# A change to a kernel

A Trainium2 kernel in Tile. Each change is traced through the code before it is run; then its result is given, and at the end why.

## The inputs

From the reference program:

~~~python
D_MODEL = 1024
BATCH = 1
SEQ = 1024
DEPTH = 1
GRID_W = 64
CTX_LEN = 256
MLSTM_HEADS = 4
MLSTM_DH = 128
MLSTM_W = MLSTM_HEADS * MLSTM_DH
MLSTM_CHUNK = 64
QK_CONV = 3
N_GATES = 4 * MLSTM_HEADS
ATTN_HEADS = 8
KV_HEADS = 2
ATTN_DH = 64
ATTN_W = ATTN_HEADS * ATTN_DH
KV_W = KV_HEADS * ATTN_DH
GQA_GROUP = ATTN_HEADS // KV_HEADS
WINDOW = 128
ATTN_BLOCK = 128
ROPE_BASE = 10000.0
ROPE_AXIS_PAIRS = ATTN_DH // 4
MIX_W = MLSTM_W + ATTN_W
IN_SPLITS = (2 * MLSTM_W, 3 * MLSTM_W, 4 * MLSTM_W, 4 * MLSTM_W + N_GATES,
             4 * MLSTM_W + N_GATES + ATTN_W, 4 * MLSTM_W + N_GATES + ATTN_W + KV_W)
IN_COLS = 4 * MLSTM_W + N_GATES + ATTN_W + 2 * KV_W
D_FF = 2816
FFN_CONV = 3
EPS = 1e-6
kernel_name = 'hymba_mlstm_swa_convglu_dit'
_drawn_inputs = setup_inputs
def setup_inputs(seed: int = 0) -> dict:
    key = jax.random.key(seed)
    ks = jax.random.split(key, 20)
    nrm = lambda k, shape, s: jax.random.normal(k, shape, jnp.float32) * s
    f_bias = jnp.linspace(3.0, 6.0, MLSTM_HEADS, dtype=jnp.float32)
    zero_h = jnp.zeros((MLSTM_HEADS,), jnp.float32)
    gate_base = jnp.stack([zero_h, f_bias, zero_h, f_bias]).reshape(-1)
    return {
        'x': nrm(ks[0], (BATCH, SEQ, D_MODEL), 1.0),
        'c': nrm(ks[1], (BATCH, D_MODEL), 1.0),
        'ctx': nrm(ks[2], (BATCH, CTX_LEN, D_MODEL), 1.0),
        'c_ctx': nrm(ks[3], (D_MODEL,), 1.0),
        'w_ada': nrm(ks[4], (DEPTH, D_MODEL, 6 * D_MODEL), 0.5 * D_MODEL ** -0.5),
        'b_ada': nrm(ks[5], (DEPTH, 6 * D_MODEL), 0.02),
        'norm_mix': 1.0 + nrm(ks[6], (DEPTH, D_MODEL), 0.02),
        'norm_ffn': 1.0 + nrm(ks[7], (DEPTH, D_MODEL), 0.02),
        'w_in': nrm(ks[8], (DEPTH, D_MODEL, IN_COLS), D_MODEL ** -0.5),
        'gate_b': gate_base[None, :] + nrm(ks[9], (DEPTH, N_GATES), 0.1),
        'qk_conv_w': nrm(ks[10], (DEPTH, QK_CONV, 2 * MLSTM_W), QK_CONV ** -0.5),
        'qk_conv_b': nrm(ks[11], (DEPTH, 2 * MLSTM_W), 0.02),
        'mlstm_norm': 1.0 + nrm(ks[12], (DEPTH, MLSTM_W), 0.02),
        'attn_sink': nrm(ks[13], (DEPTH, ATTN_HEADS), 0.5),
        'w_out': nrm(ks[14], (DEPTH, MIX_W, D_MODEL), MIX_W ** -0.5),
        'w_up': nrm(ks[15], (DEPTH, D_MODEL, 2 * D_FF), D_MODEL ** -0.5),
        'ffn_conv_w': nrm(ks[16], (DEPTH, FFN_CONV, D_FF), FFN_CONV ** -0.5),
        'ffn_conv_b': nrm(ks[17], (DEPTH, D_FF), 0.02),
        'w_down': nrm(ks[18], (DEPTH, D_FF, D_MODEL), D_FF ** -0.5),
        'final_norm': 1.0 + nrm(ks[19], (D_MODEL,), 0.02),
    }
def setup_inputs(seed=0):
    import zlib
    import numpy as np
    out = dict(_drawn_inputs(seed))
    spreads = {}
    factors = {'ctx': 3.172,
     'norm_mix': 8.0,
     'norm_ffn': 8.0,
     'qk_conv_b': 173.944,
     'mlstm_norm': 32.398,
     'attn_sink': 8.0,
     'ffn_conv_b': 23.414,
     'final_norm': 22.655}
    for name, (base, spread) in spreads.items():
        noise = np.random.default_rng([zlib.crc32(name.encode()), seed]).standard_normal(out[name].shape)
        drawn = base * np.exp(spread * noise) if base else spread * noise
        out[name] = jnp.asarray(drawn.astype(out[name].dtype))
    for name, factor in factors.items():
        out[name] = (out[name] * factor).astype(out[name].dtype)
    return out
~~~

## The kernel

This version passes the check below. Parts that the changes do not touch are left out, as marked.

~~~python
from contextlib import ExitStack
import numpy as np
import concourse.bass as bass
import concourse.tile as tile
from concourse import mybir
F32 = mybir.dt.float32
F32R = mybir.dt.float32r
BF16 = mybir.dt.bfloat16
AF = mybir.ActivationFunctionType
ALU = mybir.AluOpType
AX = mybir.AxisListType
PSUM = bass.MemoryType.PSUM
DRAM = bass.MemoryType.DRAM
P = 128
D = 1024
KT = D // P
SEQ = 1024
CTX = 256
NL = SEQ // P
NC = CTX // P
NCH = NL + NC
H = 4
DH = 128
AH = 8
KVH = 2
ADH = 64
FF = 2816
NF = FF // P
KD = NF // 2
EPS = 1e-6
BIG = 1e30
XW = 272
PB = 6
RATE = 1.4
RATE3 = 0.37
QB = 2
GC = (-1, 1, 3, 5)
NA = 1
LAG = 2
LW3 = 12
FN = 7
TN = 5
SA = 2
LW = 5
WBS = (4, 4, 5, 6)
HB = 5
XB = 6
# ... lines 48 to 54 stand in the diff
               ("qkc", 32), ("ffc", 4 * NF)):
    SP[_n] = (_o, _o + _w)
    _o += _w
NSP = _o
RW = {}
_o = 0
for _n, _w in (("gain", 512), ("gate_b", 16), ("sink", 8), ("fnorm", 1024)):
    RW[_n] = (_o, _o + _w)
    _o += _w
NRW = _o
def build(tc, I, out, dbg=None):
    nc = tc.nc
    dbg = dbg or {}
    V, S, G, T = nc.vector, nc.scalar, nc.gpsimd, nc.tensor
    top = ExitStack()
    cp = top.enter_context(tc.tile_pool(name="cp", bufs=1))
    ident = cp.tile([P, P], F32, name="ident")
    identr = cp.tile([P, P], F32R, name="identr")
    identb = cp.tile([P, P], BF16, name="identb")
    ones = cp.tile([P, P], F32, name="ones")
    amask = cp.tile([P, 2, P], BF16, name="amask")
    nsink = cp.tile([P, AH], F32, name="nsink")
    sp = cp.tile([P, NSP], F32, name="sp")
    ada2 = cp.tile([P, 32], F32, name="ada2")
    scc = cp.tile([P, KT], F32, name="scc")
    eps_t = cp.tile([P, 1], F32, name="eps_t")
    cp.tile([P, 24], F32, name="pad")
    def spc(n, i=0, w=1):
        a = SP[n][0] + i
        return sp[:, a:a + w]
    def rwc(n, i=0, w=None):
        a, b = RW[n]
        return rw[:, a + i:(b if w is None else a + i + w)]
    nc.sync.dma_start(sp[:], I["sp"])
    nc.sync.dma_start(ident[:], I["cst"][:, 0])
    def dump(name, ap):
        if name in dbg:
            nc.sync.dma_start(dbg[name], ap)
    kvp = top.enter_context(tc.tile_pool(name="kvp", bufs=1, space=DRAM))
    kv_d = kvp.tile([NCH, P, 2 * P], F32, name="kv_d")
    q_d = kvp.tile([NL, P, AH, P], F32, name="q_d")
    row_d = kvp.tile([32, P], F32, name="row_d")
    x2_d = [kvp.tile([P, D], F32, name=f"x2_d{b}") for b in range(NL)]
    act_d = {(n, j): kvp.tile([P, 512], F32, name=f"act_{n}_{j}") for n in ("a11", "a12", "a22", "s1", "s2", "s3", "s4")
             for j in range(KD)}
    rstk = ExitStack()
    rp = rstk.enter_context(tc.tile_pool(name="rp", bufs=1, side="right"))
    ym = rp.tile([P, NL, 512], F32, name="ym")
    p1 = ExitStack()
    hps = [p1.enter_context(tc.tile_pool(name=f"hp{n}", bufs=1)) for n in range(2)]
    hl_ = lambda n: [hps[n].tile([P, KT, 512], F32R, name=f"hl{n}{i}", tag=f"hl{n}{i}") for i in range(2)]
    hl = [hl_(0)]
    cstk = ExitStack()
    sr = cstk.enter_context(tc.tile_pool(name="sr", bufs=2, side="right"))
    hcp = cstk.enter_context(tc.tile_pool(name="hcp", bufs=1, side="right"))
    hc = [hcp.tile([P, KT, CTX], F32R, name=f"hc{i}") for i in range(2)]
    def hsl(part, kt, c):
        if c < NC:
            return hc[part][:, kt, c * P:(c + 1) * P]
        c -= NC
        return hl[c // 4][part][:, kt, c % 4 * P:(c % 4 + 1) * P]
    st = p1.enter_context(tc.tile_pool(name="st", bufs=2))
    def load_split(src, w, rawf=None, split=True, alloc=True):
        room = lambda: [st.tile([P, KT, XW], F32R, name=n, tag=n)[:].rearrange("p a b -> p (a b)")[:, :KT * w]
                        .rearrange("p (k f) -> p k f", k=KT) for n in ("wh", "wl")]
        hi, lo = room() if alloc else (None, None)
        raws = {}
        def load(q):
            raws[q] = rawf() if rawf else sr.tile([P, 4, XW], F32, name="wr", tag="wr")
            nc.sync.dma_start(raws[q][:, :, :w], src[:, 4 * q:4 * q + 4, :])
        def cut(q):
            ks, raw = slice(4 * q, 4 * q + 4), raws[q]
            S.copy(hi[:, ks, :w], raw[:, :, :w])
            V.tensor_tensor(out=lo[:, ks, :w], in0=raw[:, :, :w], in1=hi[:, ks, :w].bitcast(F32), op=ALU.subtract)
        if split:
            for q in range(2):
                load(q)
                cut(q)
            return hi, lo
        for q in range(2):
            load(q)
        def rest():
# ... lines 137 to 139 left out
            for q in range(2):
                cut(q)
            return hi, lo
        return rest
    pdk, pkk, plk, pa_ = (ExitStack() for _ in range(4))
    pd = pdk.enter_context(tc.tile_pool(name="pd", bufs=2, space=PSUM, side="right"))
# ... lines 146 to 152 left out
    rope = xp.tile([P, 2, NL, ADH], F32, name="rope", bufs=1)
    p0 = ExitStack()
# ... lines 155 to 171 left out
    V.tensor_reduce(out=sel[:], in_=ident[:].rearrange("p (g v) -> p v g", g=4)[:, 0:2], axis=AX.X, op=ALU.add)
    V.tensor_copy(scc[:], sc[:].rearrange("p (k j) -> p k j", j=2)[:, :, 0])
    xis, pts = {}, {}
    def x_load(c):
        xis[c] = xin.tile([P, D], F32, name="xi", tag="xi")
        src = I["ctx"][c * P:(c + 1) * P, :] if c < NC else I["x"][(c - NC) * P:(c - NC + 1) * P, :]
        nc.sync.dma_start(xis[c][:], src)
# ... lines 179 to 184 left out
    def x_trans(c):
        xi = xis.pop(c)
# ... lines 187 to 191 left out
    def x_evac(c):
        for q, e in enumerate((S.copy, V.tensor_copy)):
            e(xT[:, 4 * q:4 * q + 4, c * P:(c + 1) * P], pts.pop((c, q))[:])
# ... lines 195 to 197 left out
    def ada_load(n, q, cut=1):
# ... lines 199 to 205 left out
        w = 4 // cut
        for i in range(cut):
# ... lines 208 to 211 left out
    def ada_mm(n, q):
# ... lines 213 to 216 left out
        pa, wa = pas[n], wps.pop((n, q))
# ... lines 218 to 234 left out
    def modulate(half, grp, ks=range(4)):
        t0, w, j, dst = ((0, 256, 1, hc), (256, 512, 0, hl[0]), (768, 512, 0, hl[-1]))[grp]
# ... lines 237 to 239 left out
        for kt in kts:
            hhs[kt] = ym[:, 3 + hn[0] % HB, :w]
            hn[0] += 1
            eng = V if kt % 4 in MV[grp] else G
            eng.tensor_scalar(out=hhs[kt], in0=xT[:, kt, t0:t0 + w], scalar1=modG[:, kt, j:j + 1],
                              scalar2=modS[:, kt, j:j + 1], op0=ALU.mult, op1=ALU.add)
        for kt in kts:
# ... lines 247 to 250 left out
    def mm3(ps, st_hi, st_lo, mv_hi, mv_lo, first, last):
        T.matmul(ps, st_hi, mv_hi, start=first, stop=False)
        T.matmul(ps, st_hi, mv_lo, start=False, stop=False)
        T.matmul(ps, st_lo, mv_hi, start=False, stop=last)
# ... lines 255 to 260 left out
        for kt in kts:
            mm3(px[:, :XW], hsl(0, kt, c), hsl(1, kt, c), wX[0][:, kt, :], wX[1][:, kt, :], kt == 0, kt == KT - 1)
    def px_out(c):
        px = pxs.pop(c)
# ... lines 265 to 268 left out
        else:
# ... lines 270 to 273 left out
            for i in range(2):
                G.tensor_tensor(out=ta[:, i].rearrange("p (h e) -> p h e", h=KVH),
# ... lines 276 to 279 left out
            G.tensor_tensor(out=kvv[:, :, 0], in0=tv[:, 0, :, 0], in1=tv[:, 1, :, 1], op=ALU.subtract)
            G.tensor_tensor(out=kvv[:, :, 1], in0=tv[:, 1, :, 0], in1=tv[:, 0, :, 1], op=ALU.add)
        nc.sync.dma_start(kv_d[c], kv[:])
    K0, K1 = range(4), range(4, 8)
    with tc.manual_schedule(engines={mybir.EngineType.PE, mybir.EngineType.DVE, mybir.EngineType.Activation,
                                     mybir.EngineType.Pool}):
        with tc.manual_schedule(engines={mybir.EngineType.SP}):
# ... lines 287 to 324 left out
            hl.append(hl_(1))
# ... lines 326 to 360 left out
    p0.close()
    mstk = ExitStack()
# ... lines 363 to 365 left out
    astk = ExitStack()
# ... lines 367 to 380 left out
    gi, gfl, gw, gd = g80("gi"), g80("gfl"), g80("gw"), g80("gd")
    mh, ml = g80("mh", F32R), g80("ml")
    mhf = mh[:].bitcast(F32)
    def gate_chain():
# ... lines 385 to 437 left out
        V.tensor_tensor(out=fl(gw), in0=fl(a_), in1=fl(me), op=ALU.subtract)
        S.activation(fl(gw), fl(gw), AF.Exp)
        V.tensor_scalar(out=fl(gw), in0=fl(gw), scalar1=float(DH) ** -0.5, scalar2=None, op0=ALU.mult)
# ... lines 441 to 443 left out
    def conv(dst, ps, w, cb):
        S.activation(dst, ps[:, :w], AF.Identity, bias=spc("qkc", cb + 3), scale=spc("qkc", cb + 1))
        V.scalar_tensor_tensor(out=dst[:, 1:w], in0=ps[:, 0:w - 1], scalar=spc("qkc", cb), in1=dst[:, 1:w],
                               op0=ALU.mult, op1=ALU.add)
        V.scalar_tensor_tensor(out=dst[:, 0:w - 1], in0=ps[:, 1:w], scalar=spc("qkc", cb + 2), in1=dst[:, 0:w - 1],
                               op0=ALU.mult, op1=ALU.add)
    def silu(dst, ps, w):
        S.activation(ps[:, :w], dst, AF.Tanh)
        V.scalar_tensor_tensor(out=dst, in0=ps[:, :w], scalar=1.0, in1=dst, op0=ALU.add, op1=ALU.mult)
# ... lines 453 to 456 left out
    def dense(h, wkq, wvo, kT, qT, va):
        def kq(which):
# ... lines 459 to 471 left out
            for kt in range(KT):
                for (sw, part) in parts:
                    for n in range(2):
                        T.matmul(pp[:, 512 * n:512 * n + 512], wkq[sw][:, kt, cs],
                                 hl[n][part][:, kt, :], start=kt == 0 and sw + part == 0, stop=kt == KT - 1 and part == 1)
# ... lines 477 to 481 left out
            later.append((dst, pp, SEQ))
        def vo(b):
# ... lines 484 to 490 left out
            marks.append(V.tensor_copy(ym[:, b, h * DH:(h + 1) * DH], pv[:, DH:2 * DH]).ins)
            while later:
                silu(*later.pop())
# ... lines 494 to 498 left out
        for kt in range(KT):
# ... lines 500 to 505 left out
        silu(*later.pop())
# ... lines 507 to 512 left out
        for b in range(1, NL):
# ... lines 514 to 521 left out
    def mlstm(h, kT, qT, va):
        cbk = tp.tile([P, NL, DH + 1], F32, name="cbk", tag="cbk", bufs=1)
        kwf = tp.tile([P, NCH - 1, DH], F32, name="kwf", tag="kwf", bufs=1)
        hid = tp.tile([P, NL, DH], F32, name="hid", tag="hid", bufs=1)
        hss = tp.tile([P, NL], F32, name="hss", tag="hss")
# ... lines 527 to 530 left out
        def tr(c):
# ... lines 532 to 534 left out
            if c != NC:
                kwb = tp.tile([P, DH], F32, name="kwb", tag="kwb", bufs=3)
                kins[0] = S.activation(kwb[:], pn[:, 0:P], AF.Copy, scale=g1(gw, 1, c)).ins
            if c < NCH - 1:
                V.tensor_scalar(out=kwf[:, c], in0=pn[:, 0:P], scalar1=g1(gw, 0, c), scalar2=None, op0=ALU.mult)
# ... lines 540 to 542 left out
        ahead.append(tr(order[1][1]))
        yield
        prev = None
        for i, c in enumerate(order[1][:-1]):
            pn, kwb = ahead.pop(0)
            if i + 2 < NCH - 1:
                ahead.append(tr(order[1][i + 2]))
            elif i + 2 == NCH - 1:
# ... lines 551 to 554 left out
            elif c == 0:
                nx = cbk[:, NL - 1]
            else:
                nx = cbk[:, c - NC - 1]
            if prev is None:
# ... lines 560 to 564 left out
            if i == FN and fins:
                with tc.issue_after(kins[0]):
                    fins.pop()()
            if i == TN:
                with tc.issue_after(kins[0]):
                    S.activation(yv, yv, AF.Tanh, scale=0.5)
                G.tensor_scalar(out=yv, in0=yv, scalar1=1.0, scalar2=1.0, op0=ALU.add, op1=ALU.mult)
                G.tensor_tensor(out=yv, in0=yv, in1=rwc("gain", h * DH, DH).unsqueeze(1).broadcast_to([P, NL, DH]),
# ... lines 573 to 575 left out
        def step(c, ps):
            T.matmul(ps, kwf[:, c], va[:, c], start=True, stop=True)
            nx = tp.tile([P, E1], F32, name="cst", tag="cst")
            if cf[0] is None:
                V.tensor_copy(nx[:], ps)
            else:
                V.scalar_tensor_tensor(out=nx[:], in0=cf[0], scalar=g1(gd, 0, c), in1=ps, op0=ALU.mult, op1=ALU.add)
            cf[0] = nx[:]
        def first(c):
            b = c - NC
            dm = tp.tile([P, 4, P], F32R, name="dm", tag="dm")
            for d in range(2):
                G.tensor_scalar(out=dm[:, d], in0=ident[:], scalar1=mhf[:, d, c, h:h + 1], scalar2=1.0, op0=ALU.mult, op1=ALU.mult)
                G.tensor_scalar(out=dm[:, 2 + d], in0=ident[:], scalar1=g1(ml, d, c), scalar2=1.0, op0=ALU.mult, op1=ALU.mult)
# ... lines 590 to 601 left out
        def second(c, ee):
# ... lines 603 to 610 left out
            if c < NCH - 1:
                step(c, pj[:, 2 * E1:3 * E1])
# ... lines 613 to 624 left out
        for c in range(NC):
            pn = pl.tile([P, 512], F32, name="pn", tag="l")
            step(c, pn[:, 0:E1])
# ... lines 628 to 636 left out
        def finish():
            S.activation(hss[:], hss[:], AF.Sqrt, bias=eps_t[:], scale=1.0 / DH)
            V.reciprocal(hss[:], hss[:])
            for b in range(NL):
                V.scalar_tensor_tensor(out=yv[:, b], in0=hid[:, b], scalar=hss[:, b:b + 1], in1=yv[:, b],
                                       op0=ALU.mult, op1=ALU.mult)
        if h < H - 1:
            fins.append(finish)
# ... lines 645 to 650 left out
        for kt in range(KT):
# ... lines 652 to 664 left out
    def ada_next():
        if ada_todo:
            g = ada_second(ada_todo.pop(0))
            next(g)
            if ada_prev:
                next(ada_prev.pop())
            ada_prev.append(g)
        elif ada_prev:
            next(ada_prev.pop())
# ... lines 674 to 687 left out
    def qproj(i, b):
        px = pd.tile([P, 512], F32, name="px", tag="d")
        for kt in range(KT):
# ... lines 691 to 694 left out
        if i == 0:
            zs.append(pq.tile([P, 2, 2 * P], F32, name="z", tag="p_", bufs=PB, padded_shape=[P, 2, 320]))
# ... lines 697 to 701 left out
        G.tensor_tensor(out=ta[:].rearrange("p (h e) -> p h e", h=4), in0=q4, in1=rp_(1), op=ALU.mult)
# ... lines 703 to 705 left out
        G.tensor_tensor(out=qv[:, :, 0], in0=qv[:, :, 0], in1=tv[:, :, 1], op=ALU.subtract)
        G.tensor_tensor(out=qv[:, :, 1], in0=qv[:, :, 1], in1=tv[:, :, 0], op=ALU.add)
# ... lines 708 to 719 left out
    def load_wo(kt, eng, pool, tag=None):
# ... lines 721 to 723 left out
        hi, lo = (w4(F32R, "wo4") if tag else pool.tile([P, D], F32R, name=f"wo{n}{kt}") for n in "hl")
# ... lines 725 to 741 left out
    def push(g):
        next(g)
        qpend.append(g)
        if len(qpend) > LAG:
            next(qpend.pop(0), 0)
    qseq = [(i, b) for h_ in range(2) for i in range(2) for b in range(4 * h_, 4 * h_ + 4)]
    def qgen():
        for t, (i, b) in enumerate(qseq):
# ... lines 750 to 752 left out
            for _ in range(-(-len(kgens) // max(2 * NL - 1 - t, 1))):
                push(kgens.pop(0))
            if loads:
                loads.pop(0)()
            if t == 2 * NL - 2:
# ... lines 758 to 773 left out
    for h in range(H):
        if h + 1 < H:
            wkq = load_split(I["w_h"][h + 1, 0], 256)
            late = lambda: wvo.append(load_split(I["w_h"][h + 1, 1], 256))
        else:
            wq = [load_split(I["w_q"][0], 256)]
            late = lambda: wq.append(load_split(I["w_q"][1], 256, lambda: pq.tile([P, 4, 256], F32, name="wr", tag="rga")))
            while ada_todo or ada_prev:
# ... lines 782 to 788 left out
            cstk.close()
            astk.close()
            pq = rstk.enter_context(tc.tile_pool(name="pq", bufs=1, side="right"))
# ... lines 792 to 795 left out
        with tc.manual_schedule(engines={mybir.EngineType.PE}):
            rate = RATE if nh else RATE3
            for n, _ in enumerate(mlstm(h, *cur)):
# ... lines 799 to 803 left out
                if n in (0, 9, 18):
                    with tc.issue_after(marks[-1]) if h == 0 else ExitStack():
                        ada_next()
                debt += rate * (1 + (n == 0))
                while debt > 0:
                    w = next(dn, None)
                    if w is None:
                        break
                    debt -= w
            if nh is None:
                mstk.close()
                plk.close()
# ... lines 816 to 818 left out
                wm = rstk.enter_context(tc.tile_pool(name="wm", bufs=1, side="right"))
# ... lines 820 to 823 left out
                loads += [lambda: load_vv(0), lambda: load_vv(1), lambda: wos.append(load_wo(0, V, wm))]
# ... lines 825 to 830 left out
    p1.close()
    p2 = ExitStack()
# ... lines 833 to 835 left out
    pb_ = ExitStack()
    t3 = pb_.enter_context(tc.tile_pool(name="t3", bufs=2, reuse_waits="tile"))
    xs = {}
    lastk = ExitStack()
# ... lines 840 to 843 left out
    def wout_m(b):
# ... lines 845 to 856 left out
        for n in range(2):
# ... lines 858 to 864 left out
            if n == 1:
                nc.sync.dma_start(x2_d[b][:], xb[:])
            yield
    def wout_f(b):
# ... lines 869 to 873 left out
        nc.sync.dma_start(xb[:], x2_d[b][:])
# ... lines 875 to 878 left out
        for n in range(2):
# ... lines 880 to 885 left out
            if n == 1:
                nc.sync.dma_start(x2_d[b][:], xb[:])
            yield
    class Pair:
        def __init__(self, b, g, r):
            self.b, self.g, self.r = b, g, r
            self.lb, self.hb = max(b - 1, 0), min(b + 1, NL - 1)
# ... lines 893 to 898 left out
        def S(self, j):
# ... lines 900 to 909 left out
            if b > 0:
                T.matmul(band[:, 0:P], identb[:], amask[:, 0], start=False, stop=b == NL - 1)
            if b < NL - 1:
                T.matmul(band[:, (nb - 1) * P:nb * P], identb[:], amask[:, 1], start=False, stop=True)
            self.sv[j] = sps[:, 256:256 + self.nk]
        def mxo(self, j):
            V.tensor_reduce(out=self.nm[:, j:j + 1], in_=self.sv[j], axis=AX.X, op=ALU.max, negate=True)
# ... lines 917 to 922 left out
        def nrm(self):
# ... lines 924 to 928 left out
            for j in range(2):
                w = slice(0, self.nk)
                G.tensor_scalar(out=self.p[j][:, w], in0=self.p[j][:, w], scalar1=self.ss[:, j:j + 1],
# ... lines 932 to 971 left out
    wos += [load_wo(k, (G, V)[k % 2], lw, "w4") for k in range(1, 4)]
# ... lines 973 to 978 left out
    pdk.close()
    pSs = [(pk, "pp"), (pa_.enter_context(tc.tile_pool(name="pS", bufs=1, space=PSUM, side="right")), "s")]
    pairs = [(b, g, r) for b in range(NL) for g in range(KVH) for r in range(2)]
    live = {}
    fill = [wout_m(b) for b in range(1, NL)] + [wout_f(b) for b in range(NA)]
    rate = (13 * 7 + 12 * NA) / (8.0 * (len(pairs) + 2))
    null = type("N", (), {"__getattr__": lambda s, n: (lambda *a: None)})()
    for t in range(len(pairs) + 2):
        blk, sub = divmod(t, 4)
        if sub == 0 and blk < NL:
            if blk + 1 < NL:
                lq = load_q(blk + 1)
            for kt in range(4, 8):
                if WBS[kt - 4] == blk:
                    with tc.issue_after(lq):
                        wos.append(load_wo(kt, G, wop))
        def slot(k=1.0):
            global_debt[0] += rate * k
            while fill and global_debt[0] >= 1.0:
# ... lines 998 to 1000 left out
                except StopIteration:
                    fill.pop(0)
# ... lines 1003 to 1006 left out
        A = live.get(t, null)
        B = live.get(t - 1, null)
        C = live.get(t - 2, null)
# ... lines 1010 to 1038 left out
        live.pop(t - 2, None)
# ... lines 1040 to 1042 left out
    pa_.close()
    lastk.close()
    pkk.close()
    rstk.close()
    rst2 = ExitStack()
    eW = top.enter_context(tc.tile_pool(name="eW", bufs=1, side="right", reuse_waits="tile"))
    hbp = rst2.enter_context(tc.tile_pool(name="hbp", bufs=1, side="right", reuse_waits="tile"))
    hB = [hbp.tile([P, 7, 4, 512], F32R, name=f"hB{i}") for i in range(2)]
    tbk = ExitStack()
    tbp = tbk.enter_context(tc.tile_pool(name="tbp", bufs=1, side="right", reuse_waits="tile"))
    B11, B21, B22, T1, T2, T3, T4 = range(7)
    def split2(hi, lo, src):
        S.copy(hi, src)
        V.tensor_tensor(out=lo, in0=src, in1=hi.bitcast(F32), op=ALU.subtract)
    er = eW.tile([P, 2, 512], F32, name="er")
    e0 = [eW.tile([P, 2, 512], F32R, name=f"e0{n}") for n in "hl"]
    nc.sync.dma_start(er[:], I["w_up"][0, :, 0:2].rearrange("p q k f -> p q (k f)"))
    split2(e0[0][:], e0[1][:], er[:])
    flat = lambda a: a[:].rearrange("p a b -> p (a b)")
    pu = ExitStack()
    pA = pu.enter_context(tc.tile_pool(name="pA", bufs=2, space=PSUM, reuse_waits="tile"))
    pTk = ExitStack()
    pT = pTk.enter_context(tc.tile_pool(name="pT2", bufs=4, space=PSUM, reuse_waits="tile"))
    pOk = ExitStack()
    pO = pOk.enter_context(tc.tile_pool(name="pO2", bufs=2, space=PSUM, reuse_waits="tile"))
    ys, hns, rs, pts, raws, tbs = ({} for _ in range(6))
    sub = lambda e, o, x, y: e.tensor_tensor(out=o, in0=x, in1=y, op=ALU.subtract)
    yslice = lambda b: yTa[:, :, b * P:(b + 1) * P]
    def ysplit_h(b, eng=G):
        ys[b] = [t3.tile([P, 4, P], F32R, name=f"y{n}", tag=f"y{n}", bufs=3 if n == "h" else 2) for n in "hl"]
        eng.copy(ys[b][0][:], yslice(b)) if eng is S else eng.tensor_copy(ys[b][0][:], yslice(b))
    def ysplit_l(b):
        sub(V, ys[b][1][:], yslice(b), ys[b][0][:].bitcast(F32))
    def load_x(b):
        xs[b] = t3.tile([P, D], F32, name="x2", tag="x2")[:]
        nc.sync.dma_start(xs[b], x2_d[b][:])
# ... lines 1079 to 1082 left out
        for kt in range(4):
# ... lines 1084 to 1106 left out
        for kt in (4, 5, 6, 7, 0, 1, 2, 3) if b == 4 else range(KT):
            T.transpose(pts[b][kt // w][:, kt % w], hns[b][:, kt * P:(kt + 1) * P], ident[:])
    def evac(b):
        w = KT // len(pts[b])
        raws[b] = (tbp.tile([P, 2, 4, P], F32, name="raw00") if b == 0 else
                   er[:].rearrange("p a (k t) -> p a k t", k=4) if b == 4 else
                   tbp.tile([P, 2, 4, P], F32, name="raw", tag=f"raw{b // 4}", bufs=2 - b // 4))
        for kt in (4, 5, 6, 7, 0, 1, 2, 3) if b == 4 else range(KT):
# ... lines 1115 to 1120 left out
    def split(eng, b, blk, w, src, defer=False):
        ts = slice(b % 4 * P, b % 4 * P + P)
        hi, lo = (hB[i][:, blk:blk + w, :, ts] for i in range(2))
        (V.tensor_copy if defer else S.copy)(hi, src)
        rest = lambda: sub(eng, lo, src, hi.bitcast(F32))
        return rest if defer else rest()
    def sum1(b):
        sub(V, raws[b - 4][:, 0], raws[b][:, 0], raws[b - 4][:, 0])
    def sum2(b):
        tbs[b] = tbp.tile([P, 1, 4, P], F32, name="tb", tag="tb", bufs=2)
        sub(V, tbs[b][:, 0], raws[b][:, 1], raws[b - 4][:, 0])
    def sum34(b):
        sub(G, raws[b][:, 0], raws[b][:, 1], raws[b][:, 0])
        sub(G, raws[b - 4][:, 1], raws[b - 4][:, 1], tbs[b][:, 0])
# ... lines 1135 to 1139 left out
    def prod(ps, wt, j, blk, first, last, kts=range(4)):
        for kt in kts:
            ks = slice(kt * P, kt * P + P)
            for (sw, part) in ((0, 0), (0, 1), (1, 0)):
                T.matmul(ps[:], wt[sw][:, j, ks], hB[part][:, blk, kt, :], start=first and kt == 0 and sw + part == 0,
# ... lines 1145 to 1147 left out
    fence = tc.manual_schedule(engines={mybir.EngineType.PE, mybir.EngineType.DVE, mybir.EngineType.Activation,
                                        mybir.EngineType.Pool})
    fence.__enter__()
# ... lines 1151 to 1159 left out
    for i, b in enumerate(order):
# ... lines 1161 to 1163 left out
        if prev is not None:
            sq(prev, 1)
        if pp is not None:
            evac(pp)
        if prev is not None:
# ... lines 1169 to 1173 left out
        lo = split(V if b == last else G, pp, B11, 2, raws[pp][:], True) if pp is not None and pp < 4 else None
# ... lines 1175 to 1181 left out
        if pp is not None and pp >= 4:
# ... lines 1183 to 1190 left out
        add1()
        if pp is not None and pp >= 4:
            split_t2(pp)
        nc.sync.dma_start(x2_d[b][:], xs[b])
        if i + 2 < len(order):
            load_x(order[i + 2])
    ps_a = pA.tile([P, 512], F32, name="pa", tag="a")
    prod(ps_a, e0, 0, B11, True, True)
    late()
    sq(4, 1)
    norm_b(4, True)
    evac(7)
    trans(4)
    pOk.close()
    pb_.close()
    p2.close()
    a0p = top.enter_context(tc.tile_pool(name="a0p", bufs=1, reuse_waits="tile"))
    ar0 = a0p.tile([P, 512], F32, name="ar0")
    a0 = [a0p.tile([P, 512], F32R, name=f"a0{n}") for n in "hl"]
    f = ExitStack()
    fr = f.enter_context(tc.tile_pool(name="fr", bufs=1, reuse_waits="tile"))
    fw = f.enter_context(tc.tile_pool(name="fw", bufs=5, reuse_waits="tile"))
    add = lambda e, o, x, y: e.tensor_tensor(out=o, in0=x, in1=y, op=ALU.add)
    def load_R(m):
        R = fr.tile([P, 7, 512], F32, name="R", tag="R")
        nc.sync.dma_start(R[:, 0:4], I["w_up"][m].rearrange("p q k f -> p q (k f)"))
        return R
    def wsplit(R, i, w, eng=V):
        wt = [fw.tile([P, w, 512], F32R, name=f"w{n}{w}", tag=f"w{n}{w}", bufs=5 if w == 2 else 2) for n in "hl"]
        S.copy(wt[0][:], R[:, i:i + w])
        sub(eng, wt[1][:], R[:, i:i + w], wt[0][:].bitcast(F32))
        return wt
    def load_up(m):
        R = load_R(m)
        add(V, R[:, 4], R[:, 3], R[:, 2])
        sub(V, R[:, 5], R[:, 4], R[:, 0])
        sub(G, R[:, 3], R[:, 0], R[:, 3])
        sub(G, R[:, 6], R[:, 1], R[:, 5])
        return [wsplit(R, 0, 2), wsplit(R, 4, 2), wsplit(R, 2, 2), wsplit(R, 6, 1)]
    R = load_R(0)
    add(G, R[:, 4], R[:, 3], R[:, 2])
    sub(G, R[:, 5], R[:, 4], R[:, 0])
    sub(G, R[:, 6], R[:, 1], R[:, 5])
    ps_a2 = pA.tile([P, 512], F32, name="pa2", tag="a")
    prod(ps_a2, e0, 1, B21, True, True)
    split(V, 7, B22, 1, raws[7][:, 1:2])
    sum1(7)
    wB = wsplit(R, 6, 1, V)
    evac(4)
    split(V, 4, B22, 1, raws[4][:, 1:2])
    sum1(4)
    wS = wsplit(R, 4, 2, G)
    S.copy(ar0[:], ps_a[:])
    split_t1(7)
    split_t1(4)
    sum2(7)
    sum2(4)
    split_t2(7)
    split_t2(4)
    pTk.close()
    pB = pu.enter_context(tc.tile_pool(name="pB", bufs=6, space=PSUM, reuse_waits="tile"))
    newp = lambda pool, n, t: pool.tile([P, 512], F32, name=n, tag=t)
    ps0 = {n: newp(pB, "p" + n, "b") for n in "fcbed"}
    prod(ps0["f"], wB, 0, B22, True, True)
    prod(ps0["c"], wS, 0, T1, True, True)
    prod(ps0["b"], wS, 1, T2, True, True)
    sub(G, R[:, 3], R[:, 0], R[:, 3])
    sum34(7)
    sum34(4)
    wA = wsplit(R, 2, 2, V)
    split34(7)
    split34(4)
    prod(ps0["e"], wA, 1, T3, True, True)
# ... lines 1264 to 1270 stand in the diff
        u2 = fs.tile([P, 512], F32, name="u2", tag="u2")
        u3 = fs.tile([P, 512], F32, name="u3", tag="u3", bufs=1)
        av = fs.tile([P, SEQ], F32, name="av", tag="av", bufs=1)
        vt = fs.tile([P, 512], F32, name="vt", tag="vt", bufs=1)
        tt = fs.tile([P, SEQ], F32, name="tt", tag="tt")
        if m == 0:
            a, (c_, b_, f_, e_, d_) = ar0, (ps0[n] for n in "cbfed")
            u2b = fs.tile([P, 512], F32, name="u2b", tag="u2")
            add(V, u2[:], b_[:], ar0[:])
            add(V, ar0[:], ps_a2[:], ar0[:])
            add(V, u2b[:], f_[:], u2[:])
            add(V, u3[:], e_[:], u2[:])
            add(V, av[:, h2_], c_[:], u3[:])
            add(V, av[:, h1], d_[:], u3[:])
            add(V, vt[:], c_[:], u2b[:])
        else:
            sn = fs.tile([P, 512], F32, name="sn", tag="sn")
            a = newp(pA, "pa", "a")
            prod(a, W[0], 0, B11, True, True)
            S.copy(sn[:], a[:])
            c_, b_ = newp(pB, "pc", "b"), newp(pB, "pb", "b")
            prod(b_, W[1], 1, T2, True, True)
            add(V, u2[:], b_[:], sn[:])
            prod(c_, W[1], 0, T1, True, True)
            e_ = newp(pB, "pe", "b")
            prod(e_, W[2], 1, T3, True, True)
            add(V, u3[:], e_[:], u2[:])
            add(V, av[:, h2_], c_[:], u3[:])
            prod(a, W[0], 1, B21, False, True)
            d_ = newp(pB, "pd", "b")
            prod(d_, W[2], 0, T4, True, True)
            add(V, av[:, h1], d_[:], u3[:])
            prod(c_, W[3], 0, B22, False, True)
            add(V, vt[:], c_[:], u2[:])
        S.activation(tt[:], av[:], AF.Identity, bias=w(3), scale=w(1))
        V.scalar_tensor_tensor(out=tt[:, 1:], in0=av[:, 0:SEQ - 1], scalar=w(0), in1=tt[:, 1:], op0=ALU.mult, op1=ALU.add)
        V.scalar_tensor_tensor(out=tt[:, 0:SEQ - 1], in0=av[:, 1:], scalar=w(2), in1=tt[:, 0:SEQ - 1], op0=ALU.mult,
                               op1=ALU.add)
        S.activation(tt[:], tt[:], AF.Gelu_apprx_tanh)
# ... lines 1310 to 1337 stand in the diff
            split2(e0[0][:], e0[1][:], er[:])
# ... lines 1339 to 1359 stand in the diff
    vs = [go.tile([P, 512], F32, name=f"vs{i}") for i in range(4)]
    os_ = [go.tile([P, D], F32, name=f"o{b}") for b in range(NL)]
    rn = [go.tile([P, 3], F32, name=f"rn{b}") for b in range(NL)]
# ... lines 1363 to 1397 stand in the diff
    def norm1(b, d):
        S.activation(jk_(512)[:], os_[b][:, halves[d]], AF.Square, accum_out=rn[b][:, d:d + 1])
        if d == 0:
            V.tensor_scalar(out=rn[b][:, 2:3], in0=rn[b][:, 0:1], scalar1=1.0 / D, scalar2=EPS, op0=ALU.mult, op1=ALU.add)
            G.tensor_tensor(out=os_[b][:, 0:512], in0=os_[b][:, 0:512], in1=fnr[:, 0:512], op=ALU.mult)
    def end1(b):
        o, r = os_[b], rn[b][:, 0:1]
        S.activation(r, rn[b][:, 1:2], AF.Sqrt, bias=rn[b][:, 2:3], scale=1.0 / D)
        V.reciprocal(r, r)
        V.scalar_tensor_tensor(out=o[:, 512:D], in0=o[:, 512:D], scalar=r, in1=fnr[:, 512:D], op0=ALU.mult, op1=ALU.mult)
        S.activation(o[:, 0:512], o[:, 0:512], AF.Copy, scale=r)
        for ns in halves[::-1]:
            nc.sync.dma_start(out[b * P:(b + 1) * P, ns], o[:, ns])
    def end2(b):
        o, r = os_[b], rn[b][:, 0:1]
        S.activation(jk_(D)[:], o[:], AF.Square, accum_out=r)
        S.activation(r, r, AF.Sqrt, bias=eps_t[:], scale=1.0 / D)
        V.reciprocal(r, r)
        V.scalar_tensor_tensor(out=o[:], in0=o[:], scalar=r, in1=fnr[:], op0=ALU.mult, op1=ALU.mult)
        nc.sync.dma_start(out[b * P:(b + 1) * P, :], o[:])
    X, Y = bank
    def after_m2(i):
        scaled(V, tmp_()[:], X[i][:], i, 0)
        norm1(i, 0)
        scaled(G, tmp_()[:], us[i][:], i, 1)
    def after_m5(i):
        t = tmp_()
        add(V, t[:], X[i][:], vs[i][:])
        scaled(G, t[:], t[:], 4 + i, 1)
    def after_m4(i):
        t = tmp_()
        sub(V, t[:], vs[i][:], Y[i][:])
        scaled(V, t[:], t[:], 4 + i, 0)
        end2(4 + i)
    def after_m3(i):
        scaled(V, tmp_()[:], X[i][:], i, 1)
        norm1(i, 1)
        end1(i)
    after = {"m1": lambda i: S.copy(us[i][:], X[i][:]), "m6": lambda i: add(V, us[i][:], Y[i][:], us[i][:]),
             "m2": after_m2, "m7": lambda i: add(V, vs[i][:], Y[i][:], us[i][:]), "m5": after_m5, "m4": after_m4}
    products = [("m1", X, True), ("m6", Y, True), ("m2", X, False), ("m7", Y, True), ("m5", X, True), ("m4", Y, True),
                ("m3", X, False)]
    def dprod(ps, w, ac, i, first, last, fresh):
        js = slice(i * P, i * P + P)
        for n, (sa, sw) in enumerate(((0, 0), (0, 1), (1, 0))):
# ... lines 1443 to 1488 stand in the diff
    f = lambda n: np.asarray(inp[n])
    cols = lambda a: np.ascontiguousarray(a.reshape(-1, P).T)
    w_in = f("w_in")[0]
    r = {}
    r["x"] = np.ascontiguousarray(f("x")[0])
    r["ctx"] = np.ascontiguousarray(f("ctx")[0])
    r["w_ada"] = np.ascontiguousarray(f("w_ada")[0])
    kp = lambda a: a.reshape(KT, P, -1).transpose(1, 0, 2)
    r["w_x"] = np.ascontiguousarray(kp(np.concatenate([w_in[:, 2048:2064], w_in[:, 2576:2832]], 1)))
    wh = np.empty((H, 2, P, KT, 256), np.float32)
    for h in range(H):
        s = slice(h * DH, (h + 1) * DH)
        q, k, v, o = (w_in[:, i * 512:(i + 1) * 512][:, s] for i in range(4))
        wh[h, 0] = kp(np.concatenate([k, q], 1))
        wh[h, 1] = kp(np.concatenate([v, o], 1))
    r["w_h"] = wh
    r["w_q"] = np.stack([kp(w_in[:, 2064 + 256 * i:2320 + 256 * i]) for i in range(2)])
    r["w_out"] = np.ascontiguousarray(f("w_out")[0])
    wu = f("w_up")[0]
    up = np.empty((NF, P, 4, 4, P), np.float32)
    for m in range(NF):
        va, ga = (kp(wu[:, o + m * P:o + (m + 1) * P]) for o in (FF, 0))
        for i, q in enumerate((va[:, :4], va[:, 4:], ga[:, 4:], ga[:, :4])):
            up[m, :, i] = q
    r["w_up"] = up
    r["w_down"] = np.ascontiguousarray(f("w_down")[0])
    sp = np.zeros((P, NSP), np.float32)
    def put(n, a):
        sp[:, SP[n][0]:SP[n][1]] = a
    put("c", np.stack([cols(f("c")[0]), cols(f("c_ctx"))], 2).reshape(P, -1))
    ba = f("b_ada")[0]
    put("bsh_a", cols(ba[0:1024]))
    put("bsc_a", cols(ba[1024:2048]))
    put("nmix", cols(f("norm_mix")[0]))
    put("b2", cols(ba[2048:]))
    put("nffn", cols(f("norm_ffn")[0]))
    qw = np.concatenate([f("qk_conv_w")[0], f("qk_conv_b")], 0).reshape(4, 2, H, P)[:, ::-1]
    put("qkc", qw.transpose(3, 1, 2, 0).reshape(P, 32))
    fw = np.concatenate([f("ffn_conv_w")[0], f("ffn_conv_b")], 0).reshape(4, NF, P)
    put("ffc", fw.transpose(2, 1, 0).reshape(P, 4 * NF))
    r["sp"] = sp
    r["rw"] = np.concatenate([f("mlstm_norm")[0], f("gate_b")[0], f("attn_sink")[0], f("final_norm")])[None]
    i = np.arange(P)
    cst = np.zeros((P, 7, P), np.float32)
    cst[:, 0] = np.eye(P)
    cst[:, 1] = i[:, None] <= i[None]
    cst[:, 2] = i[:, None] >= i[None]
    cst[:, 3] = np.where(i[:, None] <= i[None], 0, BIG)
    cst[:, 4] = np.where(i[:, None] >= i[None], 0, BIG)
    cst[:, 5] = np.where(i[None] >= i[:, None], 0, -BIG)
    cst[:, 6] = np.where(i[None] <= i[:, None], 0, -BIG)
    r["cst"] = cst
    t = np.arange(SEQ)
    inv = (10000.0 ** (-np.arange(16, dtype=np.float32) / 16)).astype(np.float32)
    ang = np.stack([(t // 64).astype(np.float32)[:, None] * inv, (t % 64).astype(np.float32)[:, None] * inv], 1)
    tab = np.stack([np.cos(ang), np.sin(ang)], 0).astype(np.float32)
    tab = np.repeat(tab[:, :, :, None, :], 2, 3).reshape(2, NL, P, ADH)
    r["rope"] = np.ascontiguousarray(tab.transpose(2, 0, 1, 3))
    return r
def kernel(**inputs):
    import concourse.bacc as bacc
    from concourse.bass_utils import run_bass_kernel_spmd
    packed = host_pack(inputs)
    nc = bacc.Bacc("TRN2", target_bir_lowering=False, num_devices=1, dynamic_dma_scratch_size=1024)
    arrays, aps = {}, {}
    for n, a in packed.items():
        a = np.ascontiguousarray(a)
        arrays[f"in_{n}_dram"] = a
        aps[n] = nc.dram_tensor(f"in_{n}_dram", a.shape, mybir.dt.from_np(a.dtype), kind="ExternalInput").ap()
    o = nc.dram_tensor("out_0_dram", (SEQ, D), F32, kind="ExternalOutput").ap()
    with tile.TileContext(nc) as tc:
        build(tc, aps, o)
    r = run_bass_kernel_spmd(nc, [arrays], core_ids=[0])
    return r.results[0]["out_0_dram"].reshape(1, SEQ, D)
~~~

## The check

Each version is built for the chip and then run in the instruction-level simulator with its race detector on. The run must end, and the outputs must be finite and agree with the reference within bounds. A version can fail by a data race, a semaphore race, a deadlock, NaN or inf, wrong values, a read of memory that it has not written, or a refusal by the build. The simulator fills memory that was never written with NaN and refuses most reads of bytes that still belong to an earlier tile. Tile gives a tile its slot at its first write; tiles of one tag take their slots in the order in which the code first writes them, while other ready work may be reordered; a deadlock over slots is found when the kernel is built.

## Change 1, to the kernel above

~~~diff
--- before.py
+++ after.py
@@ -48,7 +48,8 @@
 CUT = 4
 MV = ((1, 3), (1, 3), (1, 3))
 DB = 6
-HEAD, TAIL = 4, 5
+TAIL = 5
+AHEAD = 6
 SP = {}
 _o = 0
 for _n, _w in (("c", 2 * KT), ("bsh_a", KT), ("bsc_a", KT), ("nmix", KT), ("b2", 32), ("nffn", KT),
@@ -1264,7 +1265,8 @@
     prod(ps0["d"], wA, 0, T4, True, True)
     fence.__exit__(None, None, None)
     tbk.close()
-    fs = f.enter_context(tc.tile_pool(name="fs", bufs=2, reuse_waits="tile"))
+    fsk = ExitStack()
+    fs = fsk.enter_context(tc.tile_pool(name="fs", bufs=2, side="right", reuse_waits="tile"))
     def upm(m, W, before):
         w = lambda i: spc("ffc", 4 * m + i)
         h1, h2_ = slice(0, 512), slice(512, 1024)
@@ -1310,28 +1312,37 @@
         V.tensor_tensor(out=tt[:, h1], in0=a[:], in1=tt[:, h1], op=ALU.mult)
         G.tensor_tensor(out=tt[:, h2_], in0=vt[:], in1=tt[:, h2_], op=ALU.mult)
         put = lambda n, src: nc.sync.dma_start(act_d[n, m % KD][:], src)
-        if m < KD:
-            put("a11", tt[:, h1])
+        def store():
+            put(("a11", "a12")[m >= KD], tt[:, h1])
+            if m >= KD:
+                put("a22", tt[:, h2_])
+                return
             s3 = fs.tile([P, 512], F32, name="s3", tag="s3", bufs=1)
             sub(G, s3[:], tt[:, h1], tt[:, h2_])
             put("s3", s3[:])
-        else:
-            put("a12", tt[:, h1])
-            put("a22", tt[:, h2_])
+        def combine():
+            if m < KD:
+                return
             add(G, before[:, h2_], before[:, h2_], tt[:, h2_])
             put("s1", before[:, h2_])
             sub(G, before[:, h1], before[:, h2_], before[:, h1])
             put("s2", before[:, h1])
             sub(G, tt[:, h1], tt[:, h1], before[:, h1])
             put("s4", tt[:, h1])
-        return tt
+        return tt, store, combine
     def wblock(k, d, kt):
         return I["w_down"][(KD * k + kt) * P:(KD * k + kt + 1) * P, 512 * d:512 * d + 512]
-    W = tt = None
+    W = tt = combine = None
     blocks = [m for j in range(KD) for m in (j, j + KD)]
+    sp_order = tc.manual_schedule(engines={mybir.EngineType.SP})
+    sp_order.__enter__()
     for i, m in enumerate(blocks):
         nW = load_up(blocks[i + 1]) if i + 1 < NF else None
-        tt = upm(m, W, tt)
+        if combine:
+            combine()
+        tt, store, combine = upm(m, W, tt)
+        if i + 1 < NF:
+            store()
         W = nW
         if i == NF - 3:
             nc.sync.dma_start(er[:], I["w_down"][0:2 * P, 0:512].rearrange("(k p) f -> p k f", p=P))
@@ -1339,21 +1350,62 @@
             nc.sync.dma_start(ar0[:], act_d["a11", 0][:])
             split2(a0[0][:], a0[1][:], ar0[:])
     f.close()
+    g = ExitStack()
+    gb = g.enter_context(tc.tile_pool(name="gb", bufs=1, reuse_waits="tile"))
+    gr = g.enter_context(tc.tile_pool(name="gr", bufs=3, reuse_waits="tile"))
+    gw = g.enter_context(tc.tile_pool(name="gw", bufs=DB, reuse_waits="tile"))
+    b11 = [er[:, k] if k < 2 else gb.tile([P, 512], F32, name=f"b11_{k}")[:] for k in range(6)]
+    b12, b22 = [], []
+    names = ("m1", "m6", "m2", "m7", "m5", "m4", "m3")
+    steps = [(p, kt) for p in names for kt in range(KD)]
+    got, ops = {}, {0: ([e[:, 0] for e in e0], [a[:] for a in a0])}
+    def load(n):
+        if n == 0 or n >= len(steps):
+            return
+        p, kt = steps[n]
+        blk = {"m1": (0, 0), "m2": (1, 0), "m3": (1, 1)}.get(p)
+        src = {"m1": b11, "m6": b11, "m7": b22, "m5": b12, "m4": b11}.get(p)
+        if src is None:
+            src = gt.tile([P, 512], F32, name="br", tag="br", bufs=3)[:]
+        else:
+            src = src[kt]
+        if blk and n > 1:
+            nc.sync.dma_start(src, wblock(*blk, kt))
+        ar = gr.tile([P, 512], F32, name="ar", tag="ar")
+        nc.sync.dma_start(ar[:], act_d[{"m1": "a11", "m6": "s2", "m2": "a12", "m7": "s3", "m5": "s1", "m4": "a22",
+                                        "m3": "s4"}[p], kt][:])
+        got[n] = src, ar
+    def cut(n):
+        if n in ops:
+            return
+        src, ar = got.pop(n)
+        if n == 1:
+            w = [e[:, 1] for e in e0]
+        else:
+            w = [gw.tile([P, 512], F32R, name=f"d{n}", tag=f"d{n}")[:] for n in "hl"]
+            split2(w[0], w[1], src)
+        if steps[n][0] == "m2":
+            k = steps[n][1]
+            sub(G, b11[k], b11[k], src)
+        ac = [gw.tile([P, 512], F32R, name=f"a{n}", tag=f"a{n}")[:] for n in "hl"]
+        split2(ac[0], ac[1], ar[:])
+        ops[n] = w, ac
+    for n in range(1, 5):
+        load(n)
+        cut(n)
+    store()
+    combine()
+    fsk.close()
     rst2.close()
     pu.close()
-    g = ExitStack()
     pD = g.enter_context(tc.tile_pool(name="pD", bufs=1, space=PSUM, reuse_waits="tile"))
-    gb = g.enter_context(tc.tile_pool(name="gb", bufs=1, reuse_waits="tile"))
-    b11 = [er[:, k] if k < 2 else gb.tile([P, 512], F32, name=f"b11_{k}")[:] for k in range(6)]
-    gr = g.enter_context(tc.tile_pool(name="gr", bufs=3, reuse_waits="tile"))
-    gw = g.enter_context(tc.tile_pool(name="gw", bufs=DB, reuse_waits="tile"))
     gt = g.enter_context(tc.tile_pool(name="gt", bufs=1, reuse_waits="tile"))
     go = g.enter_context(tc.tile_pool(name="go", bufs=1, reuse_waits="tile"))
     bank = [pD.tile([P, 512], F32, name=f"pd{i}") for i in range(8)]
     bank = [[bank[i] for i in sl] for sl in ((1, 2, 7, 4), (5, 6, 3, 0))]
     b11 += [gt.tile([P, 512], F32, name=f"b11_{k}")[:] for k in range(6, KD)]
-    b12 = [gt.tile([P, 512], F32, name=f"b12_{k}")[:] for k in range(KD)]
-    b22 = [gt.tile([P, 512], F32, name=f"b22_{k}")[:] for k in range(KD)]
+    b12 += [gt.tile([P, 512], F32, name=f"b12_{k}")[:] for k in range(KD)]
+    b22 += [gt.tile([P, 512], F32, name=f"b22_{k}")[:] for k in range(KD)]
     gfr = go.tile([P, D], F32, name="gfr")
     fnr = go.tile([P, D], F32, name="fnr")
     us = [go.tile([P, 512], F32, name=f"us{i}") for i in range(4)]
@@ -1363,35 +1415,6 @@
     halves = (slice(0, 512), slice(512, D))
     tmp_ = lambda: go.tile([P, 512], F32, name="tm", tag="tm", bufs=3)
     jk_ = lambda w: go.tile([P, w], F32, name="jk2", tag="jk2", bufs=1)
-    def raw_w(k, d, kt):
-        r = gt.tile([P, 512], F32, name="br", tag="br", bufs=3)
-        nc.sync.dma_start(r[:], wblock(k, d, kt))
-        return r[:]
-    def operands(p, kt):
-        if p == "m1" and kt < 2:
-            w = [e[:, kt] for e in e0]
-            if kt == 0:
-                return w, [a[:] for a in a0]
-        else:
-            if p == "m1":
-                nc.sync.dma_start(b11[kt], wblock(0, 0, kt))
-                src = b11[kt]
-            elif p == "m2":
-                src = raw_w(1, 0, kt)
-                w_late.append(lambda: sub(G, b11[kt], b11[kt], src))
-            elif p == "m3":
-                src = raw_w(1, 1, kt)
-            else:
-                src = {"m6": b11, "m7": b22, "m5": b12, "m4": b11}[p][kt]
-            w = [gw.tile([P, 512], F32R, name=f"d{n}", tag=f"d{n}")[:] for n in "hl"]
-            split2(w[0], w[1], src)
-        ar = gr.tile([P, 512], F32, name="ar", tag="ar")
-        nc.sync.dma_start(ar[:], act_d[{"m1": "a11", "m6": "s2", "m2": "a12", "m7": "s3", "m5": "s1", "m4": "a22",
-                                        "m3": "s4"}[p], kt][:])
-        ac = [gw.tile([P, 512], F32R, name=f"a{n}", tag=f"a{n}")[:] for n in "hl"]
-        split2(ac[0], ac[1], ar[:])
-        return w, ac
-    w_late = []
     def scaled(e, dst, src, b, d):
         e.tensor_tensor(out=dst, in0=src, in1=gfr[:, halves[d]], op=ALU.mult)
         add(e, os_[b][:, halves[d]], dst, os_[b][:, halves[d]])
@@ -1443,46 +1466,43 @@
             T.matmul(ps[:], ac[sa][:, js], w[sw], start=first and n == 0, stop=last and n == 2,
                      skip_group_check=not fresh)
     todo = []
+    load(5)
     sums = {1 + k * 8 // 5: k for k in range(KD)}
     for t, (p, ps, fresh) in enumerate(products):
-        ops = {}
-        def step(kt, tiles):
-            if kt not in ops:
-                ops[kt] = operands(p, kt)
-            for i in tiles:
-                dprod(ps[i], *ops[kt], i, fresh and kt == 0, kt == KD - 1, fresh)
         for kt in range(KD if p != "m3" else KD - TAIL):
             n = KD * t + kt
-            if p == "m1" and kt < HEAD:
-                for tiles in ((0, 1), (2, 3)) if kt == HEAD - 1 else ((0, 1),):
-                    for k in range(HEAD) if tiles[0] else (kt,):
-                        step(k, tiles)
-            else:
-                step(kt, range(4))
-            k = sums.get(n)
-            if k is not None:
+            load(n + AHEAD)
+            cut(n)
+            for i in range(4):
+                dprod(ps[i], *ops[n], i, fresh and kt == 0, kt == KD - 1, fresh)
+            del ops[n]
+            for k in [sums[j] for j in ((1, 2) if n == 0 else (n + 2,)) if j in sums]:
                 nc.sync.dma_start(b22[k], wblock(1, 1, k))
                 nc.sync.dma_start(b12[k], wblock(0, 1, k))
+            if n in sums:
+                k = sums[n]
                 sub(G, b22[k], b22[k], b12[k])
                 sub(G, b12[k], b12[k], b11[k])
                 add(G, b11[k], b22[k], b11[k])
-            while w_late:
-                w_late.pop()()
-            if n == KD + 2:
-                for b in range(NL):
-                    nc.sync.dma_start(os_[b][:], x2_d[b][:])
-            if n == KD:
+            if KD + 6 <= n < KD + 6 + NL:
+                b = n - KD - 6
+                nc.sync.dma_start(os_[b][:], x2_d[b][:])
+            if n == KD + 4:
                 nc.sync.dma_start(gfr[:], row(3))
+            if n == KD + 5:
                 nc.sync.dma_start(fnr[:], I["rw"][0:1, 536:NRW].broadcast_to([P, D]))
             if todo and (kt % 2 == 0 or p == "m3"):
                 todo.pop(0)()
         if p != "m3":
             assert not todo
             todo = [lambda i=i, p=p: after[p](i) for i in range(4)]
+    for n in range(len(steps) - TAIL, len(steps)):
+        cut(n)
     for i in range(4):
-        for kt in range(KD - TAIL, KD):
-            step(kt, (i,))
+        for n in range(len(steps) - TAIL, len(steps)):
+            dprod(X[i], *ops[n], i, False, n == len(steps) - 1, False)
         after_m3(i)
+    sp_order.__exit__(None, None, None)
     g.close()
     top.close()
 def host_pack(inp):
~~~

### Trace

1. Hunks in order.
- Constants: `HEAD` goes, `AHEAD = 6` comes.
- Pool `fs` moves to the right side under its own stack `fsk`.
- `upm` returns `tt, store, combine`, with the puts into `act_d` moved into those two closures.
- The block loop calls the previous `combine()` before `upm` and `store()` after it, under a manual schedule of SP.
- After `f.close()`, pools `gb`, `gr`, `gw` open early. `load`/`cut` replace `operands`, and n = 1..4 run before the last `store()`/`combine()`. Then `fsk`, `rst2` and `pu` close, and `pD`, `gt`, `go` open.
- The product loop uses `load(n + AHEAD)`, `cut(n)` and direct `dprod`. The DMAs of `b22`/`b12`, `gfr`, `fnr` and `os_` move. The tail cuts its last five steps first.

2. Space and stack order. Is there room for the early pools while `fs` and `hB` live?
- The f pools take `fr` 7*2048 = 14336 bytes and `fw` 5*2*4096 + 2*2*2048 = 49152, together 63488.
- The new left pools take `gb` 4*2048 = 8192, `gr` 3*2048 = 6144 and `gw` 4 tags*6*2048 = 49152, together 63488. This equals the region just closed.
- `fs` holds u2 4096, u3 2048, av 4096, vt 2048, tt 8192, sn 4096 and s3 2048, that is 26624, as before but on the right.
- The peak therefore equals that of the block loop, whose sum does not change with the side. That sum is 63488 + 26624 + 114688 (`hB`) + 12288 (`eW`) + 6144 (`a0p`) + about 3.4 KiB (`cp`), about 221.4 KiB of 224. The DMA scratch is set to 1024.
- The late phase holds 62 KiB, `gt` 60, `go` about 66, `eW` 12, `a0p` 6 and `cp` 3.4, about 210.
- The right stack is `eW`, `hbp`, `fs`, and it closes `fs` then `hbp`. `tbk.close()` precedes the opening of `fs`.
- PSUM: `pu.close()` still precedes `pD`.

3. Block loop by hand.
- i=0, m=0: `combine` is None, `upm` writes tt0, and store puts a11 and s3.
- i=1, m=11: combine of m=0 returns. `upm` takes the second tt slot with before = tt0. Store puts a12 and a22.
- i=2, m=1: combine of m=11 is traced first and changes tt0 and tt1. Then `upm(1)` takes tt0's slot.
- Does the new tile overtake the s2 put from `before[:, h1]`? Every accessor of tt0 is traced and its release depends on them all, so the slot waits.
- The `sub` over `tt[:, h1]` in combine must follow the a12 put. Store was traced earlier and the write-after-read edge is kept.
- i=21: combine of i=20 (m=10) is empty, and `upm` takes the slot of tt(19), last used in combine(19), traced at i=20. The last store and combine follow the loop, before `fsk.close()`. All values match the old arithmetic, and s3 is taken before h2 of `before` is summed.

4. SP order inside that loop. Before the last, each trip puts on SP: R of the next block, the old combine's puts, this store's puts, and at `i == NF - 3` also the loads of `er` and `ar0`. R has one slot, released by adds and splits on ScalarE, VectorE and GpSimd. Some of those splits wait for `fw` slots freed by this block's matmuls. Those matmuls need weights already split and PSUM, never a later SP DMA. No cycle forms.

5. Prologue loads.
- `load(1)`: src = `b11[1]` = `er[:, 1]`, filled by the DMA at `i == NF - 3`; only `ar` is loaded, from a11,1. `cut(1)` uses `e[:, 1]` of `e0`, written by the `split2` there.
- `load(2..4)` write `b11[2..4]` in `gb`, with `blk and n > 1` true.
- Names: `gt` is read only for m2/m3, the first at n=22, after it is bound. `b11`, `b12` and `b22` grow by `+=` on the same lists. The `n` in `for n in "hl"` is local to the comprehension, so `steps[n][0]` keeps its index.
- `ar` has 3 slots, and load(4) waits for cut(1), which needs only `gw` space in the old f region. That space frees when block 21's matmuls end. Those do not need the last store, which sits after these loads on SP, so there is no cycle.

6. Product loop: can `ar` with three buffers deadlock at a distance of six?
- n=2: load(8) needs the slot of ar(5), read by cut(5), traced three trips later. Slots are given at first write and releases come from all traced accessors, so the SP queue stalls until cut(5) runs.
- Does cut(5) need any SP item behind load(8)? It reads `b11[5]` and ar(5), both earlier on SP. `gw` has 6 slots, and cut(n+3) waits at most for dprod(n-3).
- Only SP has a fixed order here, so ScalarE and VectorE can issue cut(5).
- `br` has the same form: load(28) waits for cut(25), whose data came earlier.
- n=44: the fresh X matmul waits for `after_m2`, which needs `gfr` (n=15), `fnr` (n=16) and `os_` (n=17..24), all far before it on SP.
- n=66: load(72) goes out, then out DMAs from `end2`. They wait on compute from m5/m4, whose operands are loaded.
- n=70: load(76) is last and needs cut(73) in the tail, which needs the `gw` slot of step 67, freed by its dprod. n=71 asks for 77, which returns.

7. Weights and sums.
- `sums` keys are 1,2,4,5,7,9,10,12,13,15,17. n=0 fetches keys 1 and 2; n fetches key n+2, so 4 at n=2 and 17 at n=15. None is missed.
- Sum k changes `b11[k]` at 1 + 8k//5, not before the m1 cut at k: k=0 at n=1, k=10 at 17. m6 reads it at 11+k: k=10 at 21 > 17.
- m2 subtracts in cut(22+k), after m6's cut and all sums, and m4 reads from 55 on.
- m7 and m5 read `b22` and `b12` from 33 and 44.
- Could GpSimd's in-place `sub` precede ScalarE's `split2` read of `b11`? The read is traced first in each case, so an edge exists.

8. Tail and PSUM. cut(72..76) holds five tiles of six; cut(76) reuses step 70's slot after all four dprods. Flags: start only at `fresh and kt == 0`, so m2 and m3 accumulate onto m1 and m5 as before. The last stop is at n == 76. Each bank holds one group. Evacuation of X and Y is traced before the product that writes them again begins: `assert not todo` holds, since four pops occur at kt 0,2,4,6, and in m3 the pops come at 0..3.

9. DRAM. Reads of s2 (load(11) at n=5), s3, s1 and s4 all follow the last combine in trace and SP order. Issue order alone would not suffice, because the Trainium skill's DMA page says completion semaphores alone order DMAs. `act_d` entries are tracked tiles, so the waits are generated. `x2_d` likewise.

10. Weighing. No fault was found. The riskiest access is the `ar` DMA of `load(n + AHEAD)` through three slots under fixed SP order. It is closed because the DMAs whose data `cut(n + 3)` needs, those of `load(n + 3)` among them, stand earlier on SP. A hidden use of `HEAD` or a closer space limit remains unlikely. The forecast is that the check passes.

Verdict before the run: it passes the check (chance of passing: 86 in 100).

### Result

The version passed the check.

## Why change 1 passed

A near version read memory that it had not written, or went out of bounds:

~~~text
RuntimeError: Attempt to read data for sbuf tensor b22_0_11539 (id: 1382) accessed memory that's potentially conflicting with
  - hB0_7892 (line 1051, 
~~~

From that version to this one:

~~~diff
--- before.py
+++ after.py
@@ -1477,6 +1477,5 @@
                 dprod(ps[i], *ops[n], i, fresh and kt == 0, kt == KD - 1, fresh)
             del ops[n]
-            if n + 2 in sums:
-                k = sums[n + 2]
+            for k in [sums[j] for j in ((1, 2) if n == 0 else (n + 2,)) if j in sums]:
                 nc.sync.dma_start(b22[k], wblock(1, 1, k))
                 nc.sync.dma_start(b12[k], wblock(0, 1, k))
~~~

The place most exposed is the pairing of the early DMAs of `b22[k]` and `b12[k]` with the sums that read them. The DMAs now run two trips ahead, while `if n in sums` does the arithmetic on trip n. `sums` has the keys 1, 2, 4, 5, 7, 9, 10, 12, 13, 15, 17 for k = 0 to 10.

Looking ahead by two from n = 0 reaches key 2 at the earliest, so key 1 (k = 0) would be skipped. The line `for k in [sums[j] for j in ((1, 2) if n == 0 else (n + 2,)) if j in sums]` fetches k = 0 and 1 on trip 0 and each other k once.

The near version had `if n + 2 in sums`. Its trip 1 ran `sub(G, b22[k], b22[k], b12[k])` for k = 0 with nothing written to either tile. The message names a read of `b22_0`, whose bytes still belonged to `hB0`. That fits `b22` being placed after `rst2.close()` in space that included `hB`.

The deciding rule is the checker's, given by the task and the message: most reads of bytes that still belong to an earlier tile, before the new tile is written, are refused. The loop code fixes which k is missed.

On a chip. No chip run of this version is shown, and a pass in the simulator leaves that open.

The trace in hindsight. The forecast was right. Step 7 decided it: it lists the eleven keys and finds that "n=0 fetches keys 1 and 2; n fetches key n+2", which is exactly the gap the near version left open. Recounted: `fs` is 26624 bytes, the early pools 63488, and the sums end at n = 17, before m6 reads `b11[10]` at n = 21. The pass settles the space total near 221.4 KiB in step 2 and the doubt in step 6 about three `ar` slots under a fixed SP order. Step 10 ranked that `ar` access as riskiest rather than the first-trip fetch.

To carry over. When loads are moved a fixed number of trips ahead of their use, list every key the use loop visits and check that a prologue or the first trips fetch those below the look-ahead distance.
